# A change to a kernel

A Trainium2 kernel in Tile for eight cores. Each change is traced through the code before it is run; then its result is given, and at the end why.

## The inputs

From the reference program:

~~~python
D_MODEL = 1024
BATCH = 1
SEQ = 512
DEPTH = 1
ATTN_HEADS = 8
ATTN_HEAD_DIM = 64
ATTN_QK = ATTN_HEADS * 2 * ATTN_HEAD_DIM
ATTN_V = ATTN_HEADS * 2 * ATTN_HEAD_DIM
Q_BLOCK = 128
REL_BUCKETS = 32
REL_MAX_DIST = 128
SSM_EXPAND = 2
SSM_INNER = SSM_EXPAND * D_MODEL
SSM_HEAD_DIM = 64
SSM_HEADS = SSM_INNER // SSM_HEAD_DIM
SSM_GROUPS = 8
SSM_HEADS_PER_GROUP = SSM_HEADS // SSM_GROUPS
SSM_STATE = 128
SSM_CONV = 4
SSM_CHUNK = 128
SSM_CONV_DIM = SSM_INNER + 2 * SSM_GROUPS * SSM_STATE
FFN_DIM = ((8 * D_MODEL // 3 + 127) // 128) * 128
FFN_CONV = 3
N_BRANCHES = 2
IN_PROJ_SIZES = (ATTN_QK, ATTN_QK, ATTN_V, SSM_INNER, SSM_CONV_DIM, 2 * SSM_HEADS, N_BRANCHES * D_MODEL)
IN_PROJ_DIM = 2 * ATTN_QK + ATTN_V + SSM_INNER + SSM_CONV_DIM + 2 * SSM_HEADS + N_BRANCHES * D_MODEL
RMS_EPS = 1e-6
kernel_name = "hybrid_diffattn_bissd_convglu"
~~~

The reference program's inputs, by name, type and shape, before any split over the cores:

~~~text
x: bfloat16 [1, 512, 1024]
norm1_w: bfloat16 [1, 1024]
w_in: bfloat16 [1, 1024, 11328]
q_norm_w: bfloat16 [1, 64]
k_norm_w: bfloat16 [1, 64]
rel_bias: bfloat16 [32, 8]
lambda_q1: bfloat16 [1, 64]
lambda_k1: bfloat16 [1, 64]
lambda_q2: bfloat16 [1, 64]
lambda_k2: bfloat16 [1, 64]
subln_w: bfloat16 [1, 128]
w_attn_out: bfloat16 [1, 1024, 1024]
ssm_conv_w: bfloat16 [1, 4, 4096]
ssm_conv_b: bfloat16 [1, 4096]
dt_bias_f: bfloat16 [1, 32]
a_log_f: bfloat16 [1, 32]
dt_bias_b: bfloat16 [1, 32]
a_log_b: bfloat16 [1, 32]
d_skip: bfloat16 [1, 32]
ssm_norm_w: bfloat16 [1, 2048]
w_ssm_out: bfloat16 [1, 2048, 1024]
w_out: bfloat16 [1, 1024, 1024]
norm2_w: bfloat16 [1, 1024]
w_ffn_up: bfloat16 [1, 1024, 5632]
ffn_conv_w: bfloat16 [1, 3, 5632]
ffn_conv_b: bfloat16 [1, 5632]
w_ffn_down: bfloat16 [1, 2816, 1024]
~~~

## The kernel

This version passes the check below. Parts that the changes do not touch are left out, as marked.

~~~python
import heapq
from contextlib import ExitStack
import numpy as np
import ml_dtypes
import concourse.bass as bass
from concourse import mybir
AX = ("core_a", "core_b", "hbm")
FP = mybir.dt.float32
BF = mybir.dt.bfloat16
HF = mybir.dt.float16
ACT = mybir.ActivationFunctionType
ALU = mybir.AluOpType
EPS = 1e-6
LAMBDA_INIT = 0.8 - 0.6 * 1.0
GROUP = [list(range(8))]
def input_shard_spec():
    return {
        "rel_bias": (None, AX),
        "dt_bias_f": (None, AX),
        "dt_bias_b": (None, AX),
        "a_log_f": (None, AX),
        "a_log_b": (None, AX),
# ... lines 23 to 26 left out
def _bucket_onehot():
    d = np.arange(1024) - 511
    n = np.abs(d)
    b = np.minimum(n, 8)
    for t in (12, 16, 23, 32, 46, 64, 91):
        b = b + (n >= t)
    b = b + np.where(d > 0, 16, 0)
    return (np.arange(32)[:, None] == b[None, :]).astype(ml_dtypes.bfloat16)
def _constants():
    i = np.arange(128)
    r, c = i[:, None], i[None, :]
    mats = [r == c, r > c, r < c, r <= c, r >= c, np.ones((128, 128)), (r // 64) == (c // 64)]
    return np.concatenate([np.asarray(m, dtype=np.float32) for m in mats], axis=1).astype(ml_dtypes.bfloat16)
def _run_chains(chains):
    heap = []
    for i, ch in enumerate(chains):
        heap.append((next(ch), i, ch))
    heapq.heapify(heap)
    while heap:
        _, i, ch = heapq.heappop(heap)
        t = next(ch, None)
        if t is not None:
            heapq.heappush(heap, (t, i, ch))
def kernel(tc, ins, outs):
    nc = tc.nc
    out = outs[0]
    pid = nc.partition_id()
    const_d = nc.inline_tensor(_constants(), name="const_mats")
    onehot_d = nc.inline_tensor(_bucket_onehot(), name="bucket_onehot")
    toep_d = nc.dram_tensor("toep_scratch", [128 * 1025], BF)
    w_in = ins["w_in"][0]
    V, A, G, T = nc.vector, nc.scalar, nc.gpsimd, nc.tensor
    with ExitStack() as es:
        P = es.enter_context(tc.sbuf_pool(name="sb", bufs=1))
        W = es.enter_context(tc.sbuf_pool(name="wk", bufs=2))
        PS = es.enter_context(tc.psum_pool(name="ps", bufs=8))
        E = mybir.EngineType
        def psum(name="ps", dtype=FP, shape=None):
            return PS.tile(shape or [128, 512], dtype, name=name, tag="ps")
        def sb(shape, dtype, name, tag=None):
            return P.tile(shape, dtype, name=name, tag=tag or name)
        w1b = sb([128, 1024], BF, "w1b")
        x_sb = sb([128, 4, 1024], BF, "x_sb")
        xv = ins["x"][0].rearrange("(r p) d -> p r d", p=128)
        cm = sb([128, 7, 128], BF, "cm")
        nc.sync.dma_start(out=w1b[:], in_=ins["norm1_w"][0].partition_broadcast(128))
        for r in range(4):
            eng = nc.scalar if r % 2 == 0 else nc.sync
            eng.dma_start(out=x_sb[:, r, :], in_=xv[:, r, :])
        A.preload_act_table_set("natural_log_exp_and_others")
        G.dma_start(out=cm[:], in_=const_d[:, :].rearrange("p (a b) -> p a b", a=7))
        ident, Us, Ub, Vf, Vb, ones, blk = (cm[:, i, :] for i in range(7))
        def wtile(name, n):
            return sb([128, 8, n], BF, name)
        def wcols(dst, off, n):
            nc.sync.dma_start(
                out=dst, in_=w_in[:, bass.ds(off, n)].rearrange("(k p) n -> p k n", p=128)
            )
        wq, wk, wv, wdt = wtile("wq", 128), wtile("wk_", 128), wtile("wv", 128), wtile("wdt", 8)
# ... lines 86 to 117 left out
        G.dma_start(out=tab[:], in_=ins["rel_bias"][:, :])
        oneh_t = sb([128, 1152], BF, "oneh")
        oneh = oneh_t[0:32, 0:1024]
        G.dma_start(out=oneh, in_=onehot_d[:, :])
        G.dma_start(out=vA[0:8, :], in_=scw[:, bass.ds(pid * 256, 256)].rearrange("k (j c) -> k j c", j=2))
# ... lines 123 to 126 left out
        G.dma_start(out=vA[16:18, :], in_=ins["ssm_norm_w"][0].rearrange("(j c) -> j c", j=2))
        G.dma_start(out=vA[18:19, :], in_=ins["subln_w"][:, :])
# ... lines 129 to 138 left out
        G.dma_start(out=cbr[0:1, 0:256], in_=scb[:, bass.ds(pid * 256, 256)])
# ... lines 140 to 145 left out
        def late_vectors():
            yield 21.0
            G.dma_start(out=dsk[:], in_=ins["d_skip"][0].partition_broadcast(128))
            for i, nm in enumerate(("lambda_q1", "lambda_k1", "lambda_q2", "lambda_k2")):
                G.dma_start(out=lamv[:, i, :], in_=ins[nm][0].partition_broadcast(128))
            yield 30.0
            G.dma_start(out=vB[0:8, 0:128], in_=ins["norm2_w"][0].rearrange("(j c) -> j c", j=8))
            G.dma_start(
                out=vB[8:14, 0:352],
                in_=ins["ffn_conv_w"][0].rearrange("k (s c) -> k s c", s=2)[:, :, bass.ds(pid * 352, 352)],
            )
            G.dma_start(
                out=fbr[0:1, :].rearrange("o (s c) -> o s c", s=2),
                in_=ins["ffn_conv_b"].rearrange("o (s c) -> o s c", s=2)[:, :, bass.ds(pid * 352, 352)],
            )
        Wa = sb([128, 8, 1024], BF, "Wa")
        Ws = sb([128, 16, 1024], BF, "Ws")
        for k in range(0, 8, 2):
            nc.sync.dma_start(
                out=Wa[:, k : k + 2, :],
                in_=ins["w_attn_out"][0, k * 128 : k * 128 + 256, :].rearrange("(q p) n -> p q n", p=128),
            )
        for k in range(0, 16, 2):
            nc.sync.dma_start(
                out=Ws[:, k : k + 2, :],
                in_=ins["w_ssm_out"][0, k * 128 : k * 128 + 256, :].rearrange("(q p) n -> p q n", p=128),
            )
        Wo, Wd = [], []
        Wup = sb([128, 8, 704], BF, "Wup", "x_sb")
        wupv = ins["w_ffn_up"][0].rearrange("(k p) (s c) -> p k s c", p=128, s=2)
        for k in range(8):
            nc.sync.dma_start(
                out=Wup[:, k, :].rearrange("p (s c) -> p s c", s=2), in_=wupv[:, k, :, bass.ds(pid * 352, 352)]
            )
        xown = sb([128, 1024], BF, "xown", "w1b")
        def late_weights():
            yield 45.0
            G.memset(xown[64:128], 0.0)
            nc.sync.dma_start(out=xown[0:64], in_=ins["x"][0][bass.ds(pid * 64, 64), :])
            for i, (k0, kn, tg) in enumerate(
                ((0, 1, "wq"), (1, 1, "wk_"), (2, 2, "wBC"), (4, 2, "wx"), (6, 2, "wz"))
            ):
                t = sb([128, kn, 1024], BF, f"Wo{i}", tg)
                nc.sync.dma_start(
                    out=t[:],
                    in_=ins["w_out"][0, k0 * 128 : (k0 + kn) * 128, :].rearrange("(q p) n -> p q n", p=128),
                )
                Wo.extend(t[:, q, :] for q in range(kn))
            Wd01 = sb([128, 2, 1024], BF, "Wd01", "wg")
            nc.sync.dma_start(
                out=Wd01[:], in_=ins["w_ffn_down"][0, 0:256, :].rearrange("(q p) n -> p q n", p=128)
            )
            Wd2 = sb([128, 1024], BF, "Wd2", "wv")
            nc.sync.dma_start(out=Wd2[0:96, :], in_=ins["w_ffn_down"][0, 256:352, :])
            Wd.extend([Wd01[:, 0, :], Wd01[:, 1, :], Wd2[:]])
        def tvec(src, name, cols=1):
            t = sb([128, cols, 32], FP, name)
            pt = psum("pv", BF, [128, cols, 128])
            for c in range(cols):
                T.transpose(pt[:, c, :], src[:, c * 128 : c * 128 + 128], ident)
            V.tensor_copy(t[:], pt[:, :, 0:32])
            return t
        def a2a(dst, src):
            with tc.collective(replica_groups=GROUP, shared_outs=[dst], sems=1) as cc:
                inc = cc.remote_dma_broadcast_einops(
                    dst, src, remote_sem=cc.sems[0], rearrange="R p S f -> S p R f"
                )
                cc.wait_inc(cc.sems[0], inc, acquire=[dst])
        def ag(dst, src):
            with tc.collective(replica_groups=GROUP, shared_outs=[dst], sems=1) as cc:
                inc = cc.remote_dma_broadcast_einops(dst, src, remote_sem=cc.sems[0], repeat="R p f -> S p R f")
                cc.wait_inc(cc.sems[0], inc, acquire=[dst])
        X = {}
        hT = sb([128, 8, 512], HF, "hT")
        ss = sb([128, 4], FP, "ss")
        rst = sb([128, 4], FP, "rst")
        def norm1(r):
            t = 12.0 + 0.95 * r
            yield t
            junk = W.tile([128, 1024], BF, name="junk", bufs=1)
            xn = W.tile([128, 1024], HF, name="xn", bufs=2)
            if r < 3:
                A.activation(junk[:], x_sb[:, r, :], ACT.Square, accum_out=ss[:, r : r + 1])
                V.tensor_tensor(out=xn[:], in0=x_sb[:, r, :], in1=w1b[:], op=ALU.mult)
# ... lines 230 to 235 left out
            A.activation(rst[:, r : r + 1], ss[:, r : r + 1], ACT.Ln, scale=1.0 / 1024, bias=epsc[:, 0:1])
            A.activation(rst[:, r : r + 1], rst[:, r : r + 1], ACT.Exp, scale=-0.5)
            yield t + 1.0
            dr = W.tile([128, 128], HF, name="dr")
            V.tensor_scalar(out=dr[:], in0=ident, scalar1=rst[:, r : r + 1], scalar2=None, op0=ALU.mult)
            pts = []
            for hf in range(2):
# ... lines 243 to 250 left out
        def projT(w, a, n=128):
            p = psum("pp")
            for k in range(8):
                T.matmul(p[0:n, :], w[:, k, a : a + n], hT[:, k, :], start=(k == 0), stop=(k == 7))
            return p
        def bias():
            yield 16.6
            tabb = sb([32, 128], BF, "tabb")
            V.tensor_copy(tabb[:], tab[:].to_broadcast([32, 128]))
            tvb = sb([128, 1152], BF, "tvb")
            for h in range(2):
                p = psum("ptb")
                T.matmul(p[:], tabb[:], oneh[:, h * 512 : h * 512 + 512], start=True, stop=True)
                if h == 0:
                    A.copy(tvb[:, h * 512 : h * 512 + 512], p[:])
                else:
                    V.tensor_copy(tvb[:, h * 512 : h * 512 + 512], p[:])
            td = toep_d[:]
            G.dma_start(out=td.rearrange("(p m) -> p m", m=1025)[:, 0:1024], in_=tvb[:, 0:1024])
            yield 23.0
            X["Bw"] = Bw = sb([128, 896], BF, "Bw")
            G.dma_start(out=Bw[:], in_=td[0 : 128 * 1024].rearrange("(p m) -> p m", m=1024)[:, 127:1023])
        dgA = sb([128, 16, 128], BF, "dgA")
        dgD = sb([128, 2, 128], BF, "dgD")
        conv_cols = {"B": [8, 10, 12, 14], "C": [9, 11, 13, 15], "x0": [0, 2, 4, 6], "x1": [1, 3, 5, 7]}
# ... lines 276 to 316 left out
        def qk(i):
            yield 18.5 + 2.1 * i
            p = projT((wq, wk)[i], 0)
            yield 20.7 + 2.1 * i
            sq = W.tile([128, 512], BF, name="sq")
            A.activation(sq[:], p[:], ACT.Square)
            yield 22.9 + 0.6 * i
            p2 = psum("pn")
            T.matmul(p2[:], blk, sq[:], start=True, stop=True)
            rs = W.tile([128, 512], FP, name="rs")
            A.activation(rs[:], p2[:], ACT.Ln, scale=1.0 / 64, bias=epsc[:, 0:1])
            A.activation(rs[:], rs[:], ACT.Exp, scale=-0.5)
            X[f"qk{i}"] = t = sb([128, 512], HF, f"qk{i}")
            V.scalar_tensor_tensor(
                out=t[:], in0=p[:], scalar=(wqk[:, 0:1] if i == 0 else 1.0), in1=rs[:], op0=ALU.mult, op1=ALU.mult
            )
# ... lines 333 to 361 left out
                op0=ALU.mult, op1=ALU.mult,
            )
        def silu_from(p, name, n=128, tag=None):
            th = W.tile([128, 512], BF, name="th")
            A.activation(th[0:n], p[0:n, :], ACT.Tanh)
            t = sb([128, 512], BF, name, tag)
            V.scalar_tensor_tensor(
                out=t[0:n], in0=th[0:n], scalar=1.0, in1=p[0:n, :], op0=ALU.add, op1=ALU.mult
            )
            return t
        def conv(i):
            nm, w, a, bo = (
                ("B", wBC, 0, 256), ("C", wBC, 128, 384), ("x0", wx, 0, 0), ("x1", wx, 128, 128)
            )[i]
            t = 25.6 + 3.4 * i - (1.3 if i else 0.0)
            yield t
            p = projT(w, a)
            yield t + 2.2
            pad = pads[nm]
            A.copy(pad[:, 2:514], p[:])
            yield t + 4.2
            pc = psum("pc")
            for k in range(4):
                T.matmul(pc[:], dgA[:, conv_cols[nm][k], :], pad[:, k : k + 512], start=(k == 0), stop=False)
            T.matmul(pc[:], cbr[:, bo : bo + 128], one512[:], start=False, stop=True)
            yield t + 5.5
            X[nm] = silu_from(pc, f"cv_{nm}")
        def zproj(j):
            t = 38.6 + 2.1 * j
            yield t
            p = projT(wz, 128 * j)
            yield t + 2.2
            th = W.tile([128, 512], BF, name="th")
            A.activation(th[:], p[:], ACT.Tanh, scale=0.5)
            X[f"z{j}"] = zt = sb([128, 512], BF, f"zs{j}")
            V.scalar_tensor_tensor(out=zt[:], in0=th[:], scalar=1.0, in1=p[:], op0=ALU.add, op1=ALU.mult)
        snd_g = sb([128, 8, 2, 64], BF, "snd_g")
        rcv_g = sb([128, 8, 2, 64], BF, "rcv_g")
        def gates():
            for j in range(2):
                yield 42.8 + 2.1 * j
                p = projT(wg, 128 * j)
                A.activation(snd_g[:, :, j, :], p[:].rearrange("p (s c) -> p s c", s=8), ACT.Tanh, scale=0.5)
            yield 47.5
            A.preload_act_table_set("natural_log_exp_and_others")
            a2a(rcv_g[:].rearrange("p r j c -> p r (j c)"), snd_g[:].rearrange("p r j c -> p r (j c)"))
        snd_o = sb([128, 8, 64], BF, "snd_o")
        rcv_o = sb([128, 8, 64], BF, "rcv_o")
        def attention():
# ... lines 411 to 418 left out
            for i in range(4):
# ... lines 420 to 429 left out
                yield t + 0.6
                lgs = []
                for m in range(2):
                    lg = W.tile([128, 512], FP, name="lg", bufs=3)
                    V.tensor_tensor_reduce(
                        out=lg[:], in0=pp[m][:], in1=Bw[:, 384 - 128 * i : 896 - 128 * i], scale=1.0,
                        scalar=-3.0e38, op0=ALU.add, op1=ALU.max, accum_out=mx[:, i, m : m + 1],
# ... lines 437 to 453 left out
            AT = sb([128, 4, 512], BF, "AT")
# ... lines 455 to 469 left out
            for kb in range(4):
                T.matmul(pO[:], v_sb[:, kb, :], AT[:, kb, :], start=(kb == 0), stop=(kb == 3))
            yield 48.0
            sqo = W.tile([128, 512], BF, name="sq")
            A.activation(sqo[:], pO[:], ACT.Square)
            pn = psum("pn")
            T.matmul(pn[:], ones, sqo[:], start=True, stop=True)
            rs = W.tile([128, 512], FP, name="rs")
            A.activation(rs[:], pn[:], ACT.Ln, scale=1.0 / 128, bias=epsc[:, 0:1])
            A.activation(rs[:], rs[:], ACT.Exp, scale=-0.5)
            V.scalar_tensor_tensor(
# ... lines 481 to 489 left out
        def decays():
# ... lines 491 to 502 left out
            for c in range(4):
                yield 31.0 + 2.0 * c
                pD = psum("pD")
                for d, (lh, m) in enumerate(((Us, Vf), (Ub, Vb))):
                    vd = W.tile([128, 4, 128], BF, name=f"vd{d}")
                    V.tensor_tensor(
                        out=vd[:], in0=m.unsqueeze(1).to_broadcast([128, 4, 128]),
                        in1=da[:, c, d * 4 : d * 4 + 4].unsqueeze(2).to_broadcast([128, 4, 128]), op=ALU.mult,
# ... lines 511 to 514 left out
        S = [sb([128, 4, 256], BF, f"S{d}") for d in range(2)]
# ... lines 516 to 518 left out
        def cb_b():
            yield 34.2
            pcb = psum("pcb", FP, [128, 4, 128])
            BT, CT = X["B"], X["C"]
            for c in range(4):
                T.matmul(
                    pcb[:, c, :], BT[:, c * 128 : c * 128 + 128], CT[:, c * 128 : c * 128 + 128], start=True, stop=True
                )
            for d, m in ((0, Vf), (1, Vb)):
                V.tensor_tensor(
                    out=cbm[d][:], in0=pcb[:], in1=m.unsqueeze(1).to_broadcast([128, 4, 128]), op=ALU.mult
                )
            X["Bs"] = Bs = sb([128, 4, 128], BF, "Bs")
            p = psum("ptB", BF, [128, 4, 128])
            for c in range(4):
                T.transpose(p[:, c, :], BT[:, c * 128 : c * 128 + 128], ident)
            A.copy(Bs[:], p[:])
        def ssd():
# ... lines 537 to 555 left out
            def scaled(eng, dst, w, c):
                eng.tensor_tensor(
                    out=dst, in0=xs[:, c, :].rearrange("p (h q) -> p h q", h=4),
                    in1=w.unsqueeze(2).to_broadcast([128, 4, 64]), op=ALU.mult,
                )
# ... lines 561 to 563 left out
            for c in range(4):
                yield 42.0 + 1.4 * c
                for d in range(2):
                    scaled(V, xdt[d][:, c], dt[:, c, d * 4 : d * 4 + 4], c)
                for d in range(2):
                    M = W.tile([128, 4, 128], BF, name=f"M{d}")
                    V.tensor_tensor(
                        out=M[:], in0=Ds[c][:], in1=cbm[d][:, c, :].unsqueeze(1).to_broadcast([128, 4, 128]),
                        op=ALU.mult,
# ... lines 573 to 579 left out
        def states():
            for i in range(3):
# ... lines 582 to 599 left out
                for d in range(2):
                    c = i + 1 if d == 0 else 2 - i
                    pi = psum("pi", FP, [128, 256])
                    T.matmul(pi[:], X["C"][:, c * 128 : c * 128 + 128], S[d][:, c, :], start=True, stop=True)
                    yi = W.tile([128, 256], BF, name=f"yi{d}")
                    V.tensor_tensor(
                        out=yi[:].rearrange("p (h q) -> p h q", h=4), in0=pi[:].rearrange("p (h q) -> p h q", h=4),
                        in1=(gf if d == 0 else gb)[:, c, :].unsqueeze(2).to_broadcast([128, 4, 64]), op=ALU.mult,
# ... lines 608 to 615 left out
        def ynorm():
            yield 52.0
            pY = X["pY"]
            pn = psum("pn")
            yz = []
            for j in range(2):
                t = sb([128, 512], FP, f"yz{j}")
                V.tensor_tensor(out=t[:], in0=X[f"z{j}"][:], in1=pY[j][:], op=ALU.mult)
                yz.append(t)
                sq = W.tile([128, 512], BF, name="sq")
                A.activation(sq[:], t[:], ACT.Square)
                T.matmul(pn[:], ones, sq[:], start=(j == 0), stop=(j == 1))
            rs = W.tile([128, 512], FP, name="rs")
            A.activation(rs[:], pn[:], ACT.Ln, scale=1.0 / 256, bias=epsc[:, 1:2])
            A.activation(rs[:], rs[:], ACT.Exp, scale=-0.5)
            for j in range(2):
                V.scalar_tensor_tensor(
                    out=snd_y[:, :, j, :], in0=yz[j][:].rearrange("p (s c) -> p s c", s=8), scalar=wsn[:, j : j + 1],
                    in1=rs[:].rearrange("p (s c) -> p s c", s=8), op0=ALU.mult, op1=ALU.mult,
                )
            a2a(rcv_y[:].rearrange("p r j c -> p r (j c)"), snd_y[:].rearrange("p r j c -> p r (j c)"))
        def ffn_consts():
            yield 49.0
            X["vBT"] = vBT = tvec(vB, "vBT", 3)
            X["dgF"] = dgF = [sb([128, 9, 128], BF, f"dgF{s}", ("oneh", "tvb")[s]) for s in range(2)]
            for j in range(3):
                yield 56.0 + j
                for s in range(2):
                    for k in range(3):
                        G.tensor_scalar(
                            out=dgF[s][:, k * 3 + j, :], in0=ident, scalar1=vBT[:, j, 8 + 2 * k + s : 9 + 2 * k + s],
                            scalar2=(0.5 if s == 0 else 1.0), op0=ALU.mult, op1=ALU.mult,
                        )
                if j == 0:
                    V.tensor_scalar(out=fbr[:, 0:352], in0=fbr[:, 0:352], scalar1=0.5, scalar2=None, op0=ALU.mult)
# ... lines 651 to 699 left out
            X["rcv_h"] = rcv_h = sb([128, 8, 8, 64], BF, "rcv_h", "hT")
# ... lines 701 to 708 left out
        def ffn(j):
# ... lines 710 to 712 left out
            for s in range(2):
                yield t + 2.1 * s
                a = 352 * s + 128 * j
                p = psum("pu")
                for k in range(8):
                    T.matmul(
                        p[0:n, :].rearrange("p (r c) -> p r c", r=8), Wup[:, k, a : a + n], X["rcv_h"][:, :, k, :],
                        start=(k == 0), stop=(k == 7),
                    )
                pad = sb([128, 514], BF, f"padf{j}{s}", (("xdt0", "xdt1"), ("xw0", "xw1"), ("yz0", "yz1"))[j][s])
# ... lines 723 to 744 left out
        def down():
# ... lines 746 to 770 left out
            for half in range(2):
# ... lines 772 to 777 left out
                        T.matmul(o, rcv_d[half][:, r, mm, :], ident, start=False, stop=(r == 7))
                A.copy(fin[:, half, :], pf[0:64, :])
                ag(rcv_f[:, half], fin[:, half, :])
                eng = nc.sync if half else nc.scalar
                eng.dma_start(out=ov[:, :, half * 512 : half * 512 + 512], in_=rcv_f[:, half])
        with tc.manual_schedule(engines={E.PE, E.Activation, E.DVE, E.Pool}):
            _run_chains(
                [norm1(r) for r in range(4)]
                + [late_vectors(), late_weights(), bias(), vectors(), qk(0), qk(1), vdt()]
                + [conv(i) for i in range(4)]
                + [zproj(0), zproj(1), gates(), attention(), decays(), cb_b(), ssd(), states(), ynorm()]
                + [ffn_consts(), outproj(), ffn(0), ffn(1), ffn(2), down()]
            )
~~~

## The check

Each version is built for the chip and then run in the instruction-level simulator with its race detector on. The run must end, and the outputs must be finite and agree with the reference within bounds. A version can fail by a data race, a semaphore race, a deadlock, NaN or inf, wrong values, a read of memory that it has not written, or a refusal by the build. The simulator fills memory that was never written with NaN and refuses most reads of bytes that still belong to an earlier tile. Tile gives a tile its slot at its first write; tiles of one tag take their slots in the order in which the code first writes them, while other ready work may be reordered; a deadlock over slots is found when the kernel is built. The race detector takes semaphore waits and drains, with what follows from them, as order. Queue order serves between TensorE's matmuls and transposes, except in the row-tile case below; on another engine it does not order a compute instruction's write after an earlier compute instruction's read, whatever the distance. It also counts as data races, when nothing orders them, two engines on one PSUM bank and 32-partition quadrant, reads included; two matmuls from different row tiles of one tiling mode into one bank and quadrant; and two Pool instructions in which different Q7 cores both read or both write the same 16 partitions, the cores being counted from each operand's start partition. A wait on an engine's compute instruction covers its earlier compute instructions. Most reads of SBUF or PSUM bytes last written under another tensor's name are refused, padding included.

## Change 1, to the kernel above

~~~diff
--- before.py
+++ after.py
@@ -1,4 +1,4 @@
-import heapq
+import re
 from contextlib import ExitStack
 import numpy as np
 import ml_dtypes
@@ -37,16 +37,275 @@
     r, c = i[:, None], i[None, :]
     mats = [r == c, r > c, r < c, r <= c, r >= c, np.ones((128, 128)), (r // 64) == (c // 64)]
     return np.concatenate([np.asarray(m, dtype=np.float32) for m in mats], axis=1).astype(ml_dtypes.bfloat16)
-def _run_chains(chains):
-    heap = []
-    for i, ch in enumerate(chains):
-        heap.append((next(ch), i, ch))
-    heapq.heapify(heap)
-    while heap:
-        _, i, ch = heapq.heappop(heap)
-        t = next(ch, None)
-        if t is not None:
-            heapq.heappush(heap, (t, i, ch))
+class _Ref:
+    def __init__(self, vt, chain, idx):
+        self.vt, self.chain, self.idx = vt, chain, idx
+    def __getitem__(self, key):
+        k = key if isinstance(key, tuple) else (key,)
+        p = k[0] if isinstance(k[0], slice) else slice(None)
+        lo = 0 if p.start is None else p.start
+        hi = self.vt.shape[0] if p.stop is None else p.stop
+        q = slice(lo // 32, -(-hi // 32)) if (lo, hi) != (0, self.vt.shape[0]) else slice(None)
+        return _Ref(self.vt, self.chain + [("get", k)], self.idx[(q,) + k[1:]])
+    def rearrange(self, pattern, **sizes):
+        left, right = (s.strip() for s in pattern.split("->"))
+        toks = lambda s: [g.strip("()").split() for g in re.findall(r"\([^)]*\)|\S+", s)]
+        shape, names = [], []
+        for g, n in zip(toks(left), self.idx.shape):
+            known = 1
+            for a in g:
+                known *= sizes.get(a, 1)
+            for a in g:
+                shape.append(sizes[a] if a in sizes and len(g) > 1 else n // known if len(g) > 1 else n)
+                names.append(a)
+        r = toks(right)
+        idx = self.idx.reshape(shape).transpose([names.index(a) for g in r for a in g])
+        out, i = [], 0
+        for g in r:
+            n = 1
+            for _ in g:
+                n *= idx.shape[i]
+                i += 1
+            out.append(n)
+        return _Ref(self.vt, self.chain + [("rearrange", pattern, sizes)], idx.reshape(out))
+    def unsqueeze(self, d):
+        return _Ref(self.vt, self.chain + [("unsqueeze", d)], np.expand_dims(self.idx, d))
+    def to_broadcast(self, shape):
+        return _Ref(self.vt, self.chain + [("to_broadcast", shape)], self.idx)
+    def real(self):
+        ap = self.vt.tile
+        for c in self.chain:
+            if c[0] == "get":
+                ap = ap[c[1] if len(c[1]) > 1 else c[1][0]]
+            elif c[0] == "rearrange":
+                ap = ap.rearrange(c[1], **c[2])
+            else:
+                ap = getattr(ap, c[0])(c[1])
+        return ap
+class _Tile(_Ref):
+    def __init__(self, shape, dtype, name, tag, make, slots):
+        n = max(1, shape[0] // 32)
+        idx = np.arange(n * int(np.prod(shape[1:]))).reshape([n] + list(shape[1:]))
+        super().__init__(self, [], idx)
+        self.shape, self.dtype, self.name, self.tag, self.make, self.slots = shape, dtype, name, tag, make, slots
+        self.size, self.tile, self.slot, self.uses, self.left = idx.size, None, None, [], 0
+class _Op:
+    def __init__(self, eng, fn, args, kw, cost, outs, ins, order=None):
+        self.eng, self.calls, self.cost, self.outs, self.ins = eng, [(fn, args, kw)], cost, outs, ins
+        self.deps, self.users, self.done, self.bias, self.order = {}, [], None, 0.0, order
+        self.lat, self.asyn, self.hold, self.xfer, self.psums, self.kind = 0.2, False, False, None, [], None
+class _Program:
+    LAT = {"PE": 0.21, "ACT": 0.19, "DVE": 0.12, "POOL": 0.15, "SP": 0.0}
+    def __init__(self):
+        self.ops, self.access, self.tags, self.bias = [], {}, {}, 0.0
+    def record(self, op):
+        same = self.ops[-1] if self.ops else None
+        vt = op.outs[0].vt if op.outs else None
+        if (
+            op.eng == "PE" and same is not None and same.eng == "PE" and same.outs[0].vt is vt
+            and not getattr(same, "closed", False)
+        ):
+            same.calls += op.calls
+            same.cost += op.cost
+            target = same
+        else:
+            op.i = len(self.ops)
+            op.bias = self.bias
+            self.ops.append(op)
+            target = op
+        for ref, w in [(r, True) for r in op.outs] + [(r, False) for r in op.ins]:
+            t = ref.vt
+            mask = np.zeros(t.size, bool)
+            mask[ref.idx.ravel()] = True
+            acc = self.access.setdefault(id(t), [])
+            if not acc:
+                self.first_touch(t, target)
+            for o, ow, om in acc:
+                if o is not target and (w or ow) and not (w and ow and o.asyn and op.asyn) and (om & mask).any():
+                    target.deps[o] = True
+            if w:
+                acc[:] = [a for a in acc if a[0] is target or (a[2] & ~mask).any()]
+            acc.append((target, w, mask))
+            if target not in t.uses:
+                t.uses.append(target)
+        return target
+    def first_touch(self, t, op):
+        lst = self.tags.setdefault(t.tag, [])
+        lst.append(t)
+        t.prev = lst[-1 - t.slots] if t.slots > 0 and len(lst) > t.slots else None
+    def run(self, t0, order_tags=("SP",)):
+        ops = self.ops
+        for lst in self.tags.values():
+            for t in lst:
+                if t.prev is not None:
+                    for u in t.uses:
+                        for o in t.prev.uses:
+                            if o is not u and o not in u.deps and o.i < u.i:
+                                u.deps[o] = True
+        phase, members, load = [], [], None
+        for o in ops:
+            if o.kind == "load":
+                for m in members:
+                    o.deps.setdefault(m, False)
+                if load is not None:
+                    o.deps.setdefault(load, False)
+                load, members = o, []
+            elif o.kind is not None:
+                members.append(o)
+                o.deps.setdefault(load, False)
+        last = {}
+        for o in ops:
+            if o.order is not None:
+                if o.order in last:
+                    o.deps.setdefault(last[o.order], False)
+                last[o.order] = o
+        for o in ops:
+            for d in o.deps:
+                d.users.append(o)
+        for o in reversed(ops):
+            o.prio = o.cost + o.lat + max((u.prio for u in o.users), default=0.0)
+        for o in ops:
+            o.prio += o.bias
+            o.wait = len(o.deps)
+        psum = [t for t in self.tags.get("ps", [])]
+        for t in psum:
+            t.left = len(t.uses)
+        free = {e: t0 for e in ("PE", "ACT", "DVE", "POOL", "SP")}
+        dma_free = t0
+        slot_free = [t0] * 8
+        ready = [o for o in ops if o.wait == 0]
+        out = []
+        while ready:
+            best = {}
+            ests = []
+            for o in ready:
+                est = free[o.eng]
+                for d, data in o.deps.items():
+                    est = max(est, d.vis if data and (d.eng != o.eng or d.asyn) else d.end)
+                need = [r.vt for r in o.outs if r.vt.tag == "ps" and r.vt.slot is None]
+                if need:
+                    s = min(range(8), key=lambda k: slot_free[k])
+                    if slot_free[s] == float("inf"):
+                        continue
+                    est = max(est, slot_free[s])
+                ests.append((est, o))
+                b = best.get(o.eng)
+                if b is None or est < b:
+                    best[o.eng] = est
+            assert ests, "no psum bank can be given to a ready instruction"
+            eng = min(best, key=lambda e: best[e])
+            est, o = max(
+                ((est, o) for est, o in ests if o.eng == eng and est <= best[eng] + 0.15),
+                key=lambda x: (x[1].prio - 3.0 * (x[0] - best[eng]), -x[1].i),
+            )
+            ready.remove(o)
+            o.start = est
+            for r in o.outs:
+                t = r.vt
+                if t.tag == "ps" and t.slot is None:
+                    t.slot = max(
+                        (k for k in range(8) if slot_free[k] <= est), key=lambda k: slot_free[k]
+                    )
+                    slot_free[t.slot] = float("inf")
+            if o.asyn:
+                o.end = est + o.issue
+                if o.xfer is not None:
+                    begin = max(dma_free, o.end + o.pre)
+                    dma_free = begin + o.xfer
+                    o.vis = dma_free + o.post
+                else:
+                    o.vis = o.end + o.post
+                if o.hold:
+                    o.end = o.vis
+            else:
+                o.end = est + o.cost
+                o.vis = o.end + self.LAT[o.eng]
+            free[o.eng] = o.end
+            out.append(o)
+            for t in o.psums:
+                t.left -= 1
+                t.freeat = max(getattr(t, "freeat", 0.0), o.vis)
+                if t.left == 0:
+                    slot_free[t.slot] = t.freeat
+            for u in o.users:
+                u.wait -= 1
+                if u.wait == 0:
+                    ready.append(u)
+        assert len(out) == len(ops), "cyclic order"
+        return out
+    def emit(self, order):
+        for o in order:
+            for fn, args, kw in o.calls:
+                for r in list(args) + list(kw.values()):
+                    if isinstance(r, _Ref) and r.vt.tile is None:
+                        r.vt.tile = r.vt.make(r.vt)
+                fix = lambda r: r.real() if isinstance(r, _Ref) else r
+                fn(*[fix(a) for a in args], **{k: fix(v) for k, v in kw.items()})
+class _Engine:
+    def __init__(self, prog, name, eng):
+        self._p, self._n, self._e = prog, name, eng
+    def __getattr__(self, fname):
+        fn = getattr(self._e, fname)
+        def call(*args, **kw):
+            kw = dict(kw)
+            extra_r, extra_w = kw.pop("reads", []), kw.pop("writes", [])
+            outs = [kw[k] for k in ("out", "accum_out") if isinstance(kw.get(k), _Ref)]
+            rest = list(args)
+            if "out" not in kw and rest:
+                outs.insert(0, rest.pop(0))
+            elif "out" in kw and not isinstance(kw["out"], _Ref):
+                pass
+            ins = [a for a in rest if isinstance(a, _Ref)]
+            ins += [v for k, v in kw.items() if k not in ("out", "accum_out") and isinstance(v, _Ref)]
+            outs = [o for o in outs if isinstance(o, _Ref)] + extra_w
+            ins += extra_r
+            op = _Op(self._n, fn, args, kw, self._cost(fname, outs, ins, kw), outs, ins)
+            op.asyn = fname == "dma_start"
+            if self._n == "ACT":
+                if fname.startswith("preload"):
+                    op.kind = "load"
+                elif ACT.Ln in args or ACT.Tanh in args:
+                    op.kind = "table"
+            if op.asyn:
+                ref = (outs or ins)[0]
+                quads = ref.idx.shape[0]
+                parts = min(ref.vt.shape[0], quads * 32)
+                row = ref.idx.size // quads * 2
+                run = getattr(self._p, "run_bytes", None) or row
+                op.xfer = parts * row / 330e3 * (2.0 if run < 512 else 1.0)
+                op.issue = {"SP": 0.57, "ACT": 0.57, "POOL": 0.95}[self._n]
+                op.pre, op.post, op.cost = 0.6, 1.6, 2.5 + op.xfer
+                if self._n == "SP":
+                    op.order = "SP"
+                self._p.run_bytes = None
+            op = self._p.record(op)
+            for r in outs + ins:
+                if r.vt.tag == "ps" and r.vt not in op.psums:
+                    op.psums.append(r.vt)
+            return op
+        return call
+    def _cost(self, fname, outs, ins, kw):
+        n = max([int(np.prod(r.idx.shape[1:])) for r in outs[:1]] + [1])
+        if self._n == "PE":
+            return max(n * 0.00047, 0.027) + (0.0 if n > 16 else -0.015)
+        if self._n == "ACT":
+            extra = sum(isinstance(kw.get(k), _Ref) for k in ("scale", "accum_out"))
+            if isinstance(kw.get("bias"), _Ref):
+                extra += 0.5
+            return 1.3 if fname.startswith("preload") else n / 1400 + 0.112 + 0.093 * extra
+        if self._n == "DVE":
+            if fname == "memset":
+                return n / 960 / (1 if n < 64 else 2) + 0.01
+            ps = any(r.vt.tag == "ps" or r.vt.dtype == FP for r in outs + ins)
+            wide = any(c[0] == "to_broadcast" for r in ins for c in r.chain)
+            if fname in ("tensor_tensor", "tensor_copy") and not ps and not wide:
+                return n / 1920 + 0.07
+            return n / 960 + (0.07 if n > 128 else 0.03)
+        if self._n == "POOL":
+            if fname == "tensor_tensor":
+                return n / 700 + 0.2
+            return n / 530 + 0.1 if fname != "memset" else n / 1400 + 0.05
+        return 0.1
 def kernel(tc, ins, outs):
     nc = tc.nc
     out = outs[0]
@@ -55,23 +314,35 @@
     onehot_d = nc.inline_tensor(_bucket_onehot(), name="bucket_onehot")
     toep_d = nc.dram_tensor("toep_scratch", [128 * 1025], BF)
     w_in = ins["w_in"][0]
-    V, A, G, T = nc.vector, nc.scalar, nc.gpsimd, nc.tensor
+    prog = _Program()
+    V, A, G, T, SY = (
+        _Engine(prog, n, e)
+        for n, e in (("DVE", nc.vector), ("ACT", nc.scalar), ("POOL", nc.gpsimd), ("PE", nc.tensor), ("SP", nc.sync))
+    )
     with ExitStack() as es:
         P = es.enter_context(tc.sbuf_pool(name="sb", bufs=1))
-        W = es.enter_context(tc.sbuf_pool(name="wk", bufs=2))
-        PS = es.enter_context(tc.psum_pool(name="ps", bufs=8))
+        PS = es.enter_context(tc.psum_pool(name="ps", bufs=1))
         E = mybir.EngineType
+        def make_ps(t):
+            return PS.tile(t.shape, t.dtype, name=t.name, tag=f"ps{t.slot}")
+        def make_sb(t):
+            return P.tile(t.shape, t.dtype, name=t.name, tag=t.tag)
+        def make_wk(t):
+            k = prog.tags[t.tag].index(t)
+            return P.tile(t.shape, t.dtype, name=t.name, tag=f"{t.tag}_{k % t.slots}")
         def psum(name="ps", dtype=FP, shape=None):
-            return PS.tile(shape or [128, 512], dtype, name=name, tag="ps")
+            return _Tile(shape or [128, 512], dtype, name, "ps", make_ps, 0)
         def sb(shape, dtype, name, tag=None):
-            return P.tile(shape, dtype, name=name, tag=tag or name)
+            return _Tile(shape, dtype, name, tag or name, make_sb, 1)
+        def wtmp(shape, dtype, name, bufs=2):
+            return _Tile(shape, dtype, name, "wk_" + name, make_wk, bufs)
         w1b = sb([128, 1024], BF, "w1b")
         x_sb = sb([128, 4, 1024], BF, "x_sb")
         xv = ins["x"][0].rearrange("(r p) d -> p r d", p=128)
         cm = sb([128, 7, 128], BF, "cm")
-        nc.sync.dma_start(out=w1b[:], in_=ins["norm1_w"][0].partition_broadcast(128))
+        SY.dma_start(out=w1b[:], in_=ins["norm1_w"][0].partition_broadcast(128))
         for r in range(4):
-            eng = nc.scalar if r % 2 == 0 else nc.sync
+            eng = A if r % 2 == 0 else SY
             eng.dma_start(out=x_sb[:, r, :], in_=xv[:, r, :])
         A.preload_act_table_set("natural_log_exp_and_others")
         G.dma_start(out=cm[:], in_=const_d[:, :].rearrange("p (a b) -> p a b", a=7))
@@ -79,7 +350,8 @@
         def wtile(name, n):
             return sb([128, 8, n], BF, name)
         def wcols(dst, off, n):
-            nc.sync.dma_start(
+            prog.run_bytes = 2 * n
+            SY.dma_start(
                 out=dst, in_=w_in[:, bass.ds(off, n)].rearrange("(k p) n -> p k n", p=128)
             )
         wq, wk, wv, wdt = wtile("wq", 128), wtile("wk_", 128), wtile("wv", 128), wtile("wdt", 8)
@@ -158,45 +430,47 @@
                 out=fbr[0:1, :].rearrange("o (s c) -> o s c", s=2),
                 in_=ins["ffn_conv_b"].rearrange("o (s c) -> o s c", s=2)[:, :, bass.ds(pid * 352, 352)],
             )
+        X = {}
         Wa = sb([128, 8, 1024], BF, "Wa")
         Ws = sb([128, 16, 1024], BF, "Ws")
         for k in range(0, 8, 2):
-            nc.sync.dma_start(
+            SY.dma_start(
                 out=Wa[:, k : k + 2, :],
                 in_=ins["w_attn_out"][0, k * 128 : k * 128 + 256, :].rearrange("(q p) n -> p q n", p=128),
             )
         for k in range(0, 16, 2):
-            nc.sync.dma_start(
+            SY.dma_start(
                 out=Ws[:, k : k + 2, :],
                 in_=ins["w_ssm_out"][0, k * 128 : k * 128 + 256, :].rearrange("(q p) n -> p q n", p=128),
             )
         Wo, Wd = [], []
-        Wup = sb([128, 8, 704], BF, "Wup", "x_sb")
-        wupv = ins["w_ffn_up"][0].rearrange("(k p) (s c) -> p k s c", p=128, s=2)
-        for k in range(8):
-            nc.sync.dma_start(
-                out=Wup[:, k, :].rearrange("p (s c) -> p s c", s=2), in_=wupv[:, k, :, bass.ds(pid * 352, 352)]
-            )
         xown = sb([128, 1024], BF, "xown", "w1b")
         def late_weights():
             yield 45.0
+            Wup = sb([128, 8, 704], BF, "Wup", "x_sb")
+            wupv = ins["w_ffn_up"][0].rearrange("(k p) (s c) -> p k s c", p=128, s=2)
+            for k in range(8):
+                SY.dma_start(
+                    out=Wup[:, k, :].rearrange("p (s c) -> p s c", s=2), in_=wupv[:, k, :, bass.ds(pid * 352, 352)]
+                )
+            X["Wup"] = Wup
             G.memset(xown[64:128], 0.0)
-            nc.sync.dma_start(out=xown[0:64], in_=ins["x"][0][bass.ds(pid * 64, 64), :])
+            SY.dma_start(out=xown[0:64], in_=ins["x"][0][bass.ds(pid * 64, 64), :])
             for i, (k0, kn, tg) in enumerate(
                 ((0, 1, "wq"), (1, 1, "wk_"), (2, 2, "wBC"), (4, 2, "wx"), (6, 2, "wz"))
             ):
                 t = sb([128, kn, 1024], BF, f"Wo{i}", tg)
-                nc.sync.dma_start(
+                SY.dma_start(
                     out=t[:],
                     in_=ins["w_out"][0, k0 * 128 : (k0 + kn) * 128, :].rearrange("(q p) n -> p q n", p=128),
                 )
                 Wo.extend(t[:, q, :] for q in range(kn))
             Wd01 = sb([128, 2, 1024], BF, "Wd01", "wg")
-            nc.sync.dma_start(
+            SY.dma_start(
                 out=Wd01[:], in_=ins["w_ffn_down"][0, 0:256, :].rearrange("(q p) n -> p q n", p=128)
             )
             Wd2 = sb([128, 1024], BF, "Wd2", "wv")
-            nc.sync.dma_start(out=Wd2[0:96, :], in_=ins["w_ffn_down"][0, 256:352, :])
+            SY.dma_start(out=Wd2[0:96, :], in_=ins["w_ffn_down"][0, 256:352, :])
             Wd.extend([Wd01[:, 0, :], Wd01[:, 1, :], Wd2[:]])
         def tvec(src, name, cols=1):
             t = sb([128, cols, 32], FP, name)
@@ -205,25 +479,33 @@
                 T.transpose(pt[:, c, :], src[:, c * 128 : c * 128 + 128], ident)
             V.tensor_copy(t[:], pt[:, :, 0:32])
             return t
+        def exchange(fn, dst, src):
+            op = _Op("POOL", fn, (dst, src), {}, 0.0, [dst], [src])
+            op.asyn, op.hold, op.issue, op.pre, op.post = True, True, 0.1, 0.4, 0.35
+            op.xfer = dst.idx.size // dst.idx.shape[0] * dst.vt.shape[0] * 2 / 360e3
+            op.cost = op.xfer + 1.0
+            prog.record(op)
+        def a2a_now(dst, src):
+            with tc.collective(replica_groups=GROUP, shared_outs=[dst], sems=1) as cc:
+                inc = cc.remote_dma_broadcast_einops(dst, src, remote_sem=cc.sems[0], rearrange="R p S f -> S p R f")
+                cc.wait_inc(cc.sems[0], inc, acquire=[dst])
         def a2a(dst, src):
-            with tc.collective(replica_groups=GROUP, shared_outs=[dst], sems=1) as cc:
-                inc = cc.remote_dma_broadcast_einops(
-                    dst, src, remote_sem=cc.sems[0], rearrange="R p S f -> S p R f"
-                )
-                cc.wait_inc(cc.sems[0], inc, acquire=[dst])
-        def ag(dst, src):
+            exchange(a2a_now, dst, src)
+        def ag_now(dst, src):
             with tc.collective(replica_groups=GROUP, shared_outs=[dst], sems=1) as cc:
                 inc = cc.remote_dma_broadcast_einops(dst, src, remote_sem=cc.sems[0], repeat="R p f -> S p R f")
                 cc.wait_inc(cc.sems[0], inc, acquire=[dst])
-        X = {}
+        def ag(dst, src):
+            exchange(ag_now, dst, src)
+        toep_v = _Tile([128, 1024], BF, "toep", "toep", None, 1)
         hT = sb([128, 8, 512], HF, "hT")
         ss = sb([128, 4], FP, "ss")
         rst = sb([128, 4], FP, "rst")
         def norm1(r):
             t = 12.0 + 0.95 * r
             yield t
-            junk = W.tile([128, 1024], BF, name="junk", bufs=1)
-            xn = W.tile([128, 1024], HF, name="xn", bufs=2)
+            junk = wtmp([128, 1024], BF, name="junk", bufs=1)
+            xn = wtmp([128, 1024], HF, name="xn", bufs=2)
             if r < 3:
                 A.activation(junk[:], x_sb[:, r, :], ACT.Square, accum_out=ss[:, r : r + 1])
                 V.tensor_tensor(out=xn[:], in0=x_sb[:, r, :], in1=w1b[:], op=ALU.mult)
@@ -236,7 +518,7 @@
             A.activation(rst[:, r : r + 1], ss[:, r : r + 1], ACT.Ln, scale=1.0 / 1024, bias=epsc[:, 0:1])
             A.activation(rst[:, r : r + 1], rst[:, r : r + 1], ACT.Exp, scale=-0.5)
             yield t + 1.0
-            dr = W.tile([128, 128], HF, name="dr")
+            dr = wtmp([128, 128], HF, name="dr")
             V.tensor_scalar(out=dr[:], in0=ident, scalar1=rst[:, r : r + 1], scalar2=None, op0=ALU.mult)
             pts = []
             for hf in range(2):
@@ -266,10 +548,12 @@
                 else:
                     V.tensor_copy(tvb[:, h * 512 : h * 512 + 512], p[:])
             td = toep_d[:]
-            G.dma_start(out=td.rearrange("(p m) -> p m", m=1025)[:, 0:1024], in_=tvb[:, 0:1024])
+            G.dma_start(
+                out=td.rearrange("(p m) -> p m", m=1025)[:, 0:1024], in_=tvb[:, 0:1024], writes=[toep_v]
+            )
             yield 23.0
             X["Bw"] = Bw = sb([128, 896], BF, "Bw")
-            G.dma_start(out=Bw[:], in_=td[0 : 128 * 1024].rearrange("(p m) -> p m", m=1024)[:, 127:1023])
+            G.dma_start(out=Bw[:], in_=td[0 : 128 * 1024].rearrange("(p m) -> p m", m=1024)[:, 127:1023], reads=[toep_v])
         dgA = sb([128, 16, 128], BF, "dgA")
         dgD = sb([128, 2, 128], BF, "dgD")
         conv_cols = {"B": [8, 10, 12, 14], "C": [9, 11, 13, 15], "x0": [0, 2, 4, 6], "x1": [1, 3, 5, 7]}
@@ -318,12 +602,12 @@
             yield 18.5 + 2.1 * i
             p = projT((wq, wk)[i], 0)
             yield 20.7 + 2.1 * i
-            sq = W.tile([128, 512], BF, name="sq")
+            sq = wtmp([128, 512], BF, name="sq")
             A.activation(sq[:], p[:], ACT.Square)
             yield 22.9 + 0.6 * i
             p2 = psum("pn")
             T.matmul(p2[:], blk, sq[:], start=True, stop=True)
-            rs = W.tile([128, 512], FP, name="rs")
+            rs = wtmp([128, 512], FP, name="rs")
             A.activation(rs[:], p2[:], ACT.Ln, scale=1.0 / 64, bias=epsc[:, 0:1])
             A.activation(rs[:], rs[:], ACT.Exp, scale=-0.5)
             X[f"qk{i}"] = t = sb([128, 512], HF, f"qk{i}")
@@ -362,7 +646,7 @@
                 op0=ALU.mult, op1=ALU.mult,
             )
         def silu_from(p, name, n=128, tag=None):
-            th = W.tile([128, 512], BF, name="th")
+            th = wtmp([128, 512], BF, name="th")
             A.activation(th[0:n], p[0:n, :], ACT.Tanh)
             t = sb([128, 512], BF, name, tag)
             V.scalar_tensor_tensor(
@@ -386,12 +670,15 @@
             T.matmul(pc[:], cbr[:, bo : bo + 128], one512[:], start=False, stop=True)
             yield t + 5.5
             X[nm] = silu_from(pc, f"cv_{nm}")
+        def phase(name):
+            yield 0
+            A.preload_act_table_set(name)
         def zproj(j):
             t = 38.6 + 2.1 * j
             yield t
             p = projT(wz, 128 * j)
             yield t + 2.2
-            th = W.tile([128, 512], BF, name="th")
+            th = wtmp([128, 512], BF, name="th")
             A.activation(th[:], p[:], ACT.Tanh, scale=0.5)
             X[f"z{j}"] = zt = sb([128, 512], BF, f"zs{j}")
             V.scalar_tensor_tensor(out=zt[:], in0=th[:], scalar=1.0, in1=p[:], op0=ALU.add, op1=ALU.mult)
@@ -430,7 +717,7 @@
                 yield t + 0.6
                 lgs = []
                 for m in range(2):
-                    lg = W.tile([128, 512], FP, name="lg", bufs=3)
+                    lg = wtmp([128, 512], FP, name="lg", bufs=3)
                     V.tensor_tensor_reduce(
                         out=lg[:], in0=pp[m][:], in1=Bw[:, 384 - 128 * i : 896 - 128 * i], scale=1.0,
                         scalar=-3.0e38, op0=ALU.add, op1=ALU.max, accum_out=mx[:, i, m : m + 1],
@@ -470,11 +757,11 @@
             for kb in range(4):
                 T.matmul(pO[:], v_sb[:, kb, :], AT[:, kb, :], start=(kb == 0), stop=(kb == 3))
             yield 48.0
-            sqo = W.tile([128, 512], BF, name="sq")
+            sqo = wtmp([128, 512], BF, name="sq")
             A.activation(sqo[:], pO[:], ACT.Square)
             pn = psum("pn")
             T.matmul(pn[:], ones, sqo[:], start=True, stop=True)
-            rs = W.tile([128, 512], FP, name="rs")
+            rs = wtmp([128, 512], FP, name="rs")
             A.activation(rs[:], pn[:], ACT.Ln, scale=1.0 / 128, bias=epsc[:, 0:1])
             A.activation(rs[:], rs[:], ACT.Exp, scale=-0.5)
             V.scalar_tensor_tensor(
@@ -504,7 +791,7 @@
                 yield 31.0 + 2.0 * c
                 pD = psum("pD")
                 for d, (lh, m) in enumerate(((Us, Vf), (Ub, Vb))):
-                    vd = W.tile([128, 4, 128], BF, name=f"vd{d}")
+                    vd = wtmp([128, 4, 128], BF, name=f"vd{d}")
                     V.tensor_tensor(
                         out=vd[:], in0=m.unsqueeze(1).to_broadcast([128, 4, 128]),
                         in1=da[:, c, d * 4 : d * 4 + 4].unsqueeze(2).to_broadcast([128, 4, 128]), op=ALU.mult,
@@ -566,7 +853,7 @@
                 for d in range(2):
                     scaled(V, xdt[d][:, c], dt[:, c, d * 4 : d * 4 + 4], c)
                 for d in range(2):
-                    M = W.tile([128, 4, 128], BF, name=f"M{d}")
+                    M = wtmp([128, 4, 128], BF, name=f"M{d}")
                     V.tensor_tensor(
                         out=M[:], in0=Ds[c][:], in1=cbm[d][:, c, :].unsqueeze(1).to_broadcast([128, 4, 128]),
                         op=ALU.mult,
@@ -601,7 +888,7 @@
                     c = i + 1 if d == 0 else 2 - i
                     pi = psum("pi", FP, [128, 256])
                     T.matmul(pi[:], X["C"][:, c * 128 : c * 128 + 128], S[d][:, c, :], start=True, stop=True)
-                    yi = W.tile([128, 256], BF, name=f"yi{d}")
+                    yi = wtmp([128, 256], BF, name=f"yi{d}")
                     V.tensor_tensor(
                         out=yi[:].rearrange("p (h q) -> p h q", h=4), in0=pi[:].rearrange("p (h q) -> p h q", h=4),
                         in1=(gf if d == 0 else gb)[:, c, :].unsqueeze(2).to_broadcast([128, 4, 64]), op=ALU.mult,
@@ -622,10 +909,10 @@
                 t = sb([128, 512], FP, f"yz{j}")
                 V.tensor_tensor(out=t[:], in0=X[f"z{j}"][:], in1=pY[j][:], op=ALU.mult)
                 yz.append(t)
-                sq = W.tile([128, 512], BF, name="sq")
+                sq = wtmp([128, 512], BF, name="sq")
                 A.activation(sq[:], t[:], ACT.Square)
                 T.matmul(pn[:], ones, sq[:], start=(j == 0), stop=(j == 1))
-            rs = W.tile([128, 512], FP, name="rs")
+            rs = wtmp([128, 512], FP, name="rs")
             A.activation(rs[:], pn[:], ACT.Ln, scale=1.0 / 256, bias=epsc[:, 1:2])
             A.activation(rs[:], rs[:], ACT.Exp, scale=-0.5)
             for j in range(2):
@@ -716,7 +1003,7 @@
                 p = psum("pu")
                 for k in range(8):
                     T.matmul(
-                        p[0:n, :].rearrange("p (r c) -> p r c", r=8), Wup[:, k, a : a + n], X["rcv_h"][:, :, k, :],
+                        p[0:n, :].rearrange("p (r c) -> p r c", r=8), X["Wup"][:, k, a : a + n], X["rcv_h"][:, :, k, :],
                         start=(k == 0), stop=(k == 7),
                     )
                 pad = sb([128, 514], BF, f"padf{j}{s}", (("xdt0", "xdt1"), ("xw0", "xw1"), ("yz0", "yz1"))[j][s])
@@ -778,13 +1065,16 @@
                         T.matmul(o, rcv_d[half][:, r, mm, :], ident, start=False, stop=(r == 7))
                 A.copy(fin[:, half, :], pf[0:64, :])
                 ag(rcv_f[:, half], fin[:, half, :])
-                eng = nc.sync if half else nc.scalar
+                eng = SY if half else A
                 eng.dma_start(out=ov[:, :, half * 512 : half * 512 + 512], in_=rcv_f[:, half])
+        chains = [late_vectors(), bias()] + [norm1(r) for r in range(4)]
+        chains += [vectors(), qk(0), qk(1), vdt(), phase("exp_and_others")]
+        chains += [conv(i) for i in range(4)]
+        chains += [decays(), cb_b(), zproj(0), zproj(1), gates(), ssd(), states(), attention(), ffn_consts()]
+        chains += [late_weights(), ynorm(), outproj(), ffn(0), ffn(1), ffn(2), down()]
+        for chain in chains:
+            for _ in chain:
+                pass
+        order = prog.run(8.7)
         with tc.manual_schedule(engines={E.PE, E.Activation, E.DVE, E.Pool}):
-            _run_chains(
-                [norm1(r) for r in range(4)]
-                + [late_vectors(), late_weights(), bias(), vectors(), qk(0), qk(1), vdt()]
-                + [conv(i) for i in range(4)]
-                + [zproj(0), zproj(1), gates(), attention(), decays(), cb_b(), ssd(), states(), ynorm()]
-                + [ffn_consts(), outproj(), ffn(0), ffn(1), ffn(2), down()]
-            )
+            prog.emit(prog.ops)
~~~

### Trace

1. Hunks in order.
- `heapq` becomes `re`; `_run_chains` goes.
- New `_Ref`, `_Tile`, `_Op`, `_Program`, `_Engine`: calls are recorded, PSUM slots are chosen in `run`, and calls are replayed in `emit`.
- `V, A, G, T, SY` become recorders. The PSUM pool becomes `bufs=1` with tags `ps0`..`ps7`. Pool `W` becomes tags `wk_<name>_<k>` in `P`.
- The w1b, x, Wa, Ws loads go through `SY`/`A`; the `Wup` load moves into `late_weights`, read as `X["Wup"]`.
- `a2a`/`ag` are recorded through `exchange`; `toep_v` stands for the DRAM scratch.
- `norm1`, `qk`, `silu_from`, attention, decays, ssd, states, ynorm use `wtmp`; `phase` adds a table preload.
- The tail runs each chain to its end, calls `prog.run(8.7)`, then `prog.emit(prog.ops)`.

2. Does `_Ref` index correctly? `oneh_t[0:32, 0:1024]` gives quadrant slice 0:1; a later `oneh[:, ...]` takes `slice(None)` because lo, hi equal 0, 128. `xown[64:128]` gives 2:4. `p[0:n, :]` with n=96 gives 0:3. `rearrange("p (r c) -> p r c", r=8)` on 512 columns gives 8 by 64. `real()` replays the same chain on the real tile, so operands at issue are those of the old code. These hold.

3. Are non-tile operands safe? `A.preload_act_table_set(name)` inserts a string in `outs`, and `outs = [o for o in outs if isinstance(o, _Ref)] + extra_w` drops it. The output DMA has a DRAM `out`, so `ref = (outs or ins)[0]` takes `rcv_f`. `toep_v` is popped from `kw` as `writes`/`reads`, so its `make=None` is never called. These close.

4. Do record-time names exist? `X["Wup"]` is set in `late_weights`, which runs before `ffn`. `Wo` and `Wd` fill there too, before `outproj` and `down`. `X["B"]`, `X["C"]` come from `conv` before `cb_b`; `z0`, `z1` from `zproj` before `ynorm`. `wq`, `wx`, `wz`, `wg`, `wv` are reused by `late_weights` only after the printed projections. `Wup` on tag `x_sb` now follows all four `norm1`. The bodies of vdt, vectors and outproj are partly left out; nothing is assumed from them.

5. Working SBUF tags: `k % t.slots` counts first touches in record order, which is also the order of replay. `junk` uses one slot, `lg` three, the rest two, as before. Replay agrees with the choice, and the space is the same count of buffers.

6. PSUM tags. `make_ps` uses `tag=f"ps{t.slot}"`, and `t.slot` is set in `run`, while ops are picked by estimated start. In `run` a bank returns when `t.left == 0`, at the last use in the simulated order, and the next tile takes the most recently freed bank: `max((k ... if slot_free[k] <= est), key=lambda k: slot_free[k])`. Two tiles on one bank therefore do not overlap in the list `out`, returned as `order`.

7. Which list is replayed? `order = prog.run(8.7)` is never used again; `prog.emit(prog.ops)` walks record order. Under record order nothing was proved about bank lifetimes. Question: can two tiles of one bank overlap there?

8. First trial, `ynorm`. Say DVE starts the j=1 product at t. It costs 512/960+0.07 = 0.603, so pY[1] is free near t+0.72. The j=0 Square starts at t+0.12, costs 0.478, and is visible near t+0.79, when `pn` is first written. `pn` can take pY[1]'s bank. In replay the `pn` matmul comes before the DVE read of pY[1]. PE would wait on a DVE instruction that does not need `pn`. No cycle follows there: it is only a wait.

9. Second trial, long lifetimes. `X["pY"]` is read in `ynorm` by `in1=pY[j][:]`. The chain order is `... gates(), ssd(), states(), attention(), ffn_consts()`, then `late_weights(), ynorm()`. The lines that first write pY are left out, but it must be held in `X` before `ynorm`, and its natural home is ssd or states. In record order its two banks then stay held across all of attention, including the printed `pp` pairs for i=0..3, `pO`, `pn`, and the `pv` tile of `ffn_consts`.

10. In `run`, attention depends on qk, vdt and Bw, not on ssd, so it is free to interleave with conv, decays and ssd. Attention tiles can be finished before pY is first written, and their freed banks are the recently freed ones that pY takes. Eight `pp` tiles plus the others against two of eight banks make a shared bank very likely, though the exact slots come from a simulation too long to run by hand.

11. Follow one shared bank, say `ps3` for pY[0] and for `pp[0]` of i=1. Replay issues pY's matmuls, then attention's PE write of `pp[0]`. With one buffer, that write waits for the release of pY[0], which depends on the DVE multiply in `ynorm`. DVE is under `manual_schedule`, so its queue keeps issue order: attention's `tensor_tensor_reduce` reading `pp[m]` stands before that multiply, and it needs the PE write. PE waits for DVE's later op, and DVE waits for PE. That is a cycle, unlike step 8.

12. Could it show as a data race instead? The pool tag orders the reuse of a bank through tile release, so the conflict becomes a wait rather than an unordered access. The cycle over slots is found when the kernel is built.

13. Other places. Table sets in record order: the natural_log preload, norm1 and qk Ln, then `phase("exp_and_others")`, conv, zproj and gate Tanh, then the gates' natural_log preload, attention Ln, ynorm Ln. The Trainium skill says a function missing from the active set gives wrong results silently; printed Ln and Tanh each fall after a fitting preload, and the left-out parts stay unjudged. Collectives replay in one fixed order on all cores. `run` could also stop at "no psum bank can be given", which the page cannot decide.

14. Weighing. The replayed order is not the order for which the PSUM tags were chosen, and long-lived pY banks cross a whole chain in replay. A shared bank needs only one match among many tiles. The expected failure is a slot deadlock at build; a pass would need every bank choice to be free of cross-engine cycles by luck.

Verdict before the run: it deadlocks (chance of passing: 9 in 100).

### Result

The version deadlocked.

~~~text
concourse.bass_interp.DeadlockException: Deadlock detected!
Tile pS_840 (needed by I-841, InstMatmult from kernel.py::243) is waiting for a slot of tag 'ps2' of pool 'ps' (bufs=1); all of that tag's slots are held by pY0_680.
If the tiles on a line above must be live at the same time, raise bufs= for their tag or give some of them another tag.
Core 0, ins I-843, InstMatmult from kernel.py::243 deadlocked waiting for instruction I-841, InstMatmult from kernel.py::243 to start in instruction I-843
Core 0, ins I-845, InstCustomDveAnt from kernel.py::243 deadlocked waiting for instruction I-841, InstMatmult from kernel.py::243 to complete in instruction I-845
Core 0, ins I-851, InstActivation from kernel.py::243 dead
~~~

## Trying a fix

Steps 7 and 11 found it. The message has pS_840 (I-841) waiting for 'ps2', bufs=1, held by pY0_680; the custom DVE instruction I-845 waits for I-841. Its last line is cut. The repair must replay the list for which `run` chose the banks.

~~~diff
--- before.py
+++ after.py
@@ -1078,3 +1078,3 @@
         order = prog.run(8.7)
         with tc.manual_schedule(engines={E.PE, E.Activation, E.DVE, E.Pool}):
-            prog.emit(prog.ops)
+            prog.emit(order)
~~~

In `order` a bank is given out only after the last use of its previous tile has been listed, and `t.prev` dependencies do the same for SBUF tags, so no slot wait should point forward. The new risk is the reordering itself: `record` adds no dependency between writes to disjoint columns of one PSUM tile, so a group whose `start` flag serves others could go wrong, and the Pool order changes. Left-out lines limit the certainty, but a pass is likely. Chance of passing: 80 in 100.

The patched version gave wrong values.

~~~text
AssertionError: relative error 1.311098e+00 > 2e-2
assert 1.3110977747175259 < 0.02
~~~

### A second try, on top of the first

The deadlock is gone; a fault that it hid shows: wrong values, error 1.311098e+00. Masks count partitions by quadrants, so in `late_vectors` the DMAs into `vB[0:8, 0:128]` and `vB[8:14, 0:352]` overlap. Both are `asyn`, so `record` adds no edge between them, yet the second's mask covers the first's and `acc[:] = ...` drops it. `tvec(vB, ...)` then depends on the second alone, and `order` may replay the first after it. The DMAs into `vA` at rows 0, 16 and 18 lose one another likewise, and a DMA can drop an earlier memset or read for which the next DMA needs an edge; any of these is likely the error's source. Record order hid this. A repair must drop an access only under a write that depends on it: never under an `asyn` write.

~~~diff
--- before.py
+++ after.py
@@ -124,5 +124,5 @@
                 if o is not target and (w or ow) and not (w and ow and o.asyn and op.asyn) and (om & mask).any():
                     target.deps[o] = True
-            if w:
+            if w and not op.asyn:
                 acc[:] = [a for a in acc if a[0] is target or (a[2] & ~mask).any()]
             acc.append((target, w, mask))
~~~

Every reader now depends on all the DMAs into its quadrant, and every DMA on the earlier memsets and reads; a synchronous write still prunes only what it depends on. The edges point to earlier operations, so no cycle arises, but the bank choice changes. The main doubt is another missing edge, such as `start` flags on disjoint columns of one PSUM tile in left-out lines, or a race in the new Pool order. Chance of passing: 77 in 100.

The patched version passed the check.

The run confirms both hunks together; the patched version was not run on a chip. They cure the fault and keep the recorder. "The second alone" holds of the two DMAs into `vB`; a left-out memset may stay too. "All the DMAs into its quadrant" is too wide: `(om & mask).any()` asks for shared columns as well. "Only under a write that depends on it" is not enough by itself: a DMA depends on an earlier memset that it covers, yet the next DMA gets no edge to that DMA and so loses the memset. The patch meets this as well, since it drops nothing under an `asyn` write. Which lost edge gave 1.311098e+00 was not isolated.

## Why change 1 failed

Two rules from the code decide the case. A one-buffer tag chosen by simulation is sure to fit only a replay in which the tiles of one bank still follow one another; before the change, `bufs=8` under one tag `ps` and the time-keyed `_run_chains` protected this.

Once the replay reorders calls, every needed order between operations on one tile must follow from `deps`. Dropping a covered access is safe where the covering write has an edge to it and every later user that needs the order has an edge to the covering write. Between two `asyn` writes `record` adds no edge, so the drop loses the earlier one. Tile cannot restore it, because it takes its program order from the replayed list. Before the change the calls reached Tile directly, and it tracked their accesses itself.

On a chip. The build stops while the instructions are being ordered, so no program exists and nothing reaches a chip.

The trace in hindsight. Steps 7 to 12 decided the deadlock: the unused `order`, then a pY bank held across a later chain. Step 11 followed `pp[0]` on `ps3` as an illustration; the message names another bank. Steps 9 and 11 rested on left-out lines for where pY is first written.

The message bears out the shared bank that step 10 called very likely. The result settles that `run` completed, so its assertion in step 13 did not fire. Step 3 holds: the string that `A.preload_act_table_set(name)` puts in `outs` is filtered out.

The trace missed the second fault. Step 2 works out the quadrant slices and judges the operands, but does not ask what the widened masks do to the bookkeeping in `record`, where one DMA can hide another. With `emit(order)` alone the build got past the deadlock and the values were wrong; the patched version, with `if w and not op.asyn:` as well, passed. The forecast of the first try looked at PSUM columns and the Pool order for such a risk, not at these masks.

To carry over. When a kernel computes PSUM slots from a simulated order and gives each bank a one-buffer tag, check that the list replayed is that order and not the record order; then check that each access dropped from the recorder's bookkeeping is still reached, directly or through other operations, from every later operation that must follow it.
